# A change to a kernel

A Trainium2 kernel in raw Bass. Each change is traced through the code before it is run; then its result is given, and at the end why.

## The inputs

From the reference program:

~~~python
D_MODEL = 1024
BATCH = 1
SEQ = 256
DEPTH = 1
DEC_BATCH = 8
DEC_SEQ = 1
PAST_LEN = 2048
PAGE_SIZE = 128
N_Q_HEADS = 8
N_KV_HEADS = 2
HEAD_DIM = 64
GQA_GROUP = N_Q_HEADS // N_KV_HEADS
WINDOW = 128
ATTN_BLOCK = 128
ATTN_SCALE = HEAD_DIM ** -0.5
NUM_BUCKETS = 32
MAX_DISTANCE = 128
Q_WIDTH = N_Q_HEADS * HEAD_DIM
KV_WIDTH = N_KV_HEADS * HEAD_DIM
RW_HEADS = 8
RW_HEAD = 64
RW_WIDTH = RW_HEADS * RW_HEAD
DECAY_LORA = 64
AAA_LORA = 64
GATE_LORA = 128
RW_COLS = 3 * RW_WIDTH + DECAY_LORA + AAA_LORA + GATE_LORA
RW_SPLITS = (RW_WIDTH, 2 * RW_WIDTH, 3 * RW_WIDTH, 3 * RW_WIDTH + DECAY_LORA,
             3 * RW_WIDTH + DECAY_LORA + AAA_LORA)
IN_COLS = Q_WIDTH + 2 * KV_WIDTH + RW_COLS + 2 * D_MODEL
IN_SPLITS = (Q_WIDTH, Q_WIDTH + KV_WIDTH, Q_WIDTH + 2 * KV_WIDTH,
             Q_WIDTH + 2 * KV_WIDTH + RW_COLS, Q_WIDTH + 2 * KV_WIDTH + RW_COLS + D_MODEL)
N_EXPERTS = 32
TOP_K = 4
D_EXPERT = 1024
SWIGLU_LIMIT = 7.0
SWIGLU_ALPHA = 1.702
~~~

The reference program's inputs, by name, type and shape:

~~~text
x_prompt: float32 [1, 256, 1024]
x_sample: float32 [8, 1, 1024]
cache_k: float32 [1, 8, 128, 2, 64]
cache_v: float32 [1, 8, 128, 2, 64]
state_shift: float32 [1, 8, 1792]
state_wkv: float32 [1, 8, 8, 64, 64]
c_prompt: float32 [1, 1024]
c_sample: float32 [8, 1024]
t5_table: float32 [32, 8]
w_mod: float32 [1, 1024, 6144]
b_mod: float32 [1, 6144]
norm1: float32 [1, 1024]
w_in: float32 [1, 1024, 4608]
q_norm: float32 [1, 64]
k_norm: float32 [1, 64]
sinks: float32 [1, 8]
rw_mu: float32 [1, 1792]
rw_w0: float32 [1, 512]
rw_w_w2: float32 [1, 64, 512]
rw_a0: float32 [1, 512]
rw_w_a2: float32 [1, 64, 512]
rw_w_g2: float32 [1, 128, 512]
rw_k_k: float32 [1, 512]
rw_k_a: float32 [1, 512]
rw_r_k: float32 [1, 8, 64]
rw_gn_w: float32 [1, 512]
rw_gn_b: float32 [1, 512]
w_pa: float32 [1, 512, 1024]
w_pb: float32 [1, 512, 1024]
w_o: float32 [1, 1024, 1024]
norm2: float32 [1, 1024]
w_router: float32 [1, 1024, 32]
b_router: float32 [1, 32]
w1: float32 [1, 32, 1024, 2048]
b1: float32 [1, 32, 2048]
w2: float32 [1, 32, 1024, 1024]
b2: float32 [1, 32, 1024]
~~~

## The kernel

This version passes the check below. Parts that the changes do not touch are left out, as marked.

~~~python
from contextlib import ExitStack
import numpy as np
import concourse.bass as bass
from concourse import mybir
from concourse.alu_op_type import AluOpType as ALU
F32 = mybir.dt.float32
I32 = mybir.dt.int32
U32 = mybir.dt.uint32
ACT = mybir.ActivationFunctionType
AX = mybir.AxisListType
P = 128
D = 1024
KD = D // P
NP, NS = 256, 8
T = NP + NS
TILES = [(0, 128), (128, 128), (256, NS)]
HQ, HKV, HD, GQA = 8, 2, 64, 4
WINDOW = 128
KEYS = WINDOW + 1
RW = 1792
NCH = 20
CQ, CK, CV, CR = 0, 4, 5, 6
NE, FE, C = 32, 1024, 64
NF = FE // P
MAXR = -(-T // C)
CH = 64
NCHUNK = NP // CH
# ... lines 28 to 31 left out
LEVELS = [1, 2, 4, 8, 16, 32]
# ... lines 33 to 38 left out
K_HH = K_SL + 32
K_BB = K_HH + HQ
K_S4 = K_BB + NS
K_COLS = K_S4 + NE
# ... lines 43 to 50 left out
def constants():
# ... lines 52 to 67 left out
    half = NE // 2
# ... lines 69 to 86 left out
        self.engine, self.sem, self.count, self.base = engine, sem, 0, 0
# ... lines 88 to 91 left out
def build(nc, io):
    with ExitStack() as ctx:
        sem = Sems(nc, ctx)
# ... lines 95 to 97 left out
        RZ = ring[:, RZ_SLOT:6, :, :].rearrange("p a b c -> p (a b c)")
        cst = sb("cst", [P, K_COLS])
        PT = sb("PT", [P, NCH * T])
        arena = sb("arena", [P, 16 * T + HQ * 2 * P + 14 * T])
        SG, BM = arena[:, 0:16 * T], arena[:, 16 * T:16 * T + HQ * 2 * P]
        XM = arena[:, 16 * T + HQ * 2 * P:]
# ... lines 104 to 117 left out
        sinkc = sb("sinkc", [NS * HQ, 1])
# ... lines 119 to 135 left out
        PTv = PT[:, :].rearrange("p (a b) -> p a b", b=T)
# ... lines 137 to 142 left out
        vcr, Sx, kd, vr = (view(RZ, 10368, NS, P), view(RZ, 11392, P + 2 * NS)[0:NS * HQ], view(RZ, 12424, 2, T),
# ... lines 144 to 146 left out
        GG, ZR = view(PT, 6 * T, 4, T), view(PT, 10 * T, 4, NCHUNK, 2, CH)
        BON = SQ[:, 0:4, :]
        NR, KR = view(RZ, 0, 16, P), view(RZ, 2048, 16, P)
        ZU, Br, Kr = view(RZ, 4096, 16, P), view(RZ, 6144, 16, CH), view(RZ, 7168, 16, CH)
        Vr = view(SQf, 1056, 16, CH)
        X, XX = view(XM, 0, 16, CH), view(XM, 1024, 16, CH)
        Y = view(RZ, 8320, 16, CH)
        NM = [view(RZ, 9344, 16, CH), view(RZ, 13336, 16, CH)]
        XZW = view(RZ, 8320, 16, P)
# ... lines 156 to 160 left out
        kcT, kcr = view(RZ, 6176, NS, KEYS), view(SG, 3080, NS, P)
# ... lines 162 to 186 left out
        pTs, PSf, OS = view(XRf, 2048, NS * HQ), view(XRf, 2112, NS * HQ)[0:NS], view(XRf, 2176, NS, HQ)
# ... lines 188 to 193 left out
        ps = ctx.enter_context(nc.psum_tensor("ps", [P, 8, 512], F32))
        ID = cst[:, K_ID:K_ID + P]
        II = cst[:, K_II:K_II + P]
        BO = cst[:, K_BO:K_BO + P]
        ONE = cst[:, K_ONE:K_ONE + P]
        ext_d = nc.dram_tensor("bias_by_distance", [HQ, 384], F32, kind="Internal")
        rep_d = nc.dram_tensor("bias_rows", [HQ, P, 384], F32, kind="Internal")
        def par(name, i=0):
# ... lines 202 to 237 left out
        def a_end(what):
            i = [name for name, _ in a_order].index(what)
            return sum(n for _, n in a_order[:i + 1])
        def chunk_used(g):
            kind, _, j = stream[g]
            if kind == "win" and 5 <= j < 8:
                return sem["f_done"], 4 * (j - 4)
            if kind == "modA":
                return sem["mod_a_used"], j + 1
            if kind in ("mod", "win"):
                return sem["a_done"], a_end(f"{kind}{j}")
# ... lines 249 to 254 stand in the diff
            return x.rearrange("t (b p j) -> t b j p", b=2, j=2)
        block = ctx.enter_context(nc.Block())
        @block.sync
        def _(sp):
            sp.dma_start(cst[:, 0:K_FIRST], io["cst"][:, 0:K_FIRST]).then_inc(sem["ld_first"], 16)
            sp.dma_start(crow[0:1, :], io["c_prompt"]).then_inc(sem["ld_c"], 16)
# ... lines 261 to 265 left out
            for g, (kind, src, j) in enumerate(stream):
                slot = slots_of[g]
                if g == AFTER_RWKV[0]:
                    sp.wait_ge(sem["carry_evac"], 5)
# ... lines 270 to 281 left out
                if (kind, j) == ("win", 1):
                    sp.dma_start(cst[:, K_FIRST:K_COLS], io["cst"][:, K_FIRST:K_COLS]).then_inc(sem["ld_cst"], 16)
# ... lines 284 to 307 left out
            def load(first, e, h, c):
                slot, _ = place(h, c)
# ... lines 310 to 338 left out
        def _(pool):
# ... lines 340 to 343 left out
            pool.dma_start(ext_d.ap(), ext[0:HQ, :]).then_inc(sem["ext_out"], 16)
            pool.wait_ge(sem["ext_out"], 16)
            pool.wait_ge(sem["a_done"], a_end("qk"))
            pool.dma_start(rep_d.ap(), ext_d.ap().unsqueeze(1).broadcast_to([HQ, P, 384])).then_inc(sem["ext_out"], 16)
# ... lines 348 to 358 left out
            for hp in range(4):
                chain(pool.tensor_scalar(TM[:, hp, :], r[:, hp, :], par("rw_r_k", hp), None, ALU.mult))
# ... lines 361 to 363 left out
            def by_chunk(x):
                return x[:, :, 0:NP].rearrange("p h (c t) -> p h c t", t=CH)
            chain(pool.tensor_tensor(ZR[:, :, :, 0, :], by_chunk(NK), by_chunk(eM), ALU.mult))
            chain(pool.tensor_tensor(ZR[:, :, :, 1, :], by_chunk(r), by_chunk(eP), ALU.mult))
            chain(pool.tensor_tensor(Bh, Aa[:, :, 0:NP], eN, ALU.mult))
            chain(pool.tensor_tensor(Kh, k_mod[:, :, 0:NP], eN, ALU.mult))
            chain(pool.tensor_copy(pcol[:, :, :], by_chunk(eP)[:, :, :, CH - 1]))
            pool.wait_ge(sem["qk_ready"], 1)
            parity = BO[:, 0::64].unsqueeze(1).broadcast_to([P, 32, 2])
            for q, src in enumerate((NK[:, :, NP:T], dec[:, :, :], Aa[:, :, NP:T], k_mod[:, :, NP:T], r[:, :, NP:T], vv[:, :, NP:T])):
                out = EXP[:, q, :].rearrange("p (b i s) -> p i b s", i=4, s=2)
                for i in range(4):
                    ins = pool.tensor_tensor(out[:, i], src[:, i, :].unsqueeze(2).broadcast_to([P, NS, 2]),
                                             parity[:, 0:NS, :], ALU.mult)
                chain(ins)
            pool.sem_inc(sem["zr_ready"], 1)
            pool.wait_ge(sem["qk_ready"], 1)
            for vh in range(2):
                pool.dma_start(S0[64 * vh:64 * vh + 64, :, :], state_half(io["state_wkv"], vh)).then_inc(sem["ld_s0"], 16)
            pool.wait_ge(sem["kvrow_evac"], 1)
            pool.dma_start(io["k_prompt"], kvr[:, 0, :]).then_inc(sem["st_kv"], 16)
# ... lines 385 to 391 stand in the diff
                pool.wait_ge(sem["nr_ready"], 2)
                pool.wait_ge(sem["kr_ready"], 2)
                if i >= 2:
                    pool.wait_ge(sem["y_done"], 2 * i - 2)
                    pool.wait_ge(sem["x_ready"], 2)
                mask = cst[:, K_LV + 64 * i:K_LV + 64 * i + 64].unsqueeze(1).broadcast_to([P, 16, CH])
                pool.tensor_tensor(NM[i % 2], NR[:, :, 0:CH], mask, ALU.mult).then_inc(sem["nm_ready"], 1)
            pool.wait_ge(sem["smp_step"], 1)
            for vh in range(2):
                pool.dma_start(state_half(io["wkv_sample"], vh), S0[64 * vh:64 * vh + 64, :, :]).then_inc(sem["st_s"], 16)
# ... lines 402 to 413 left out
        def _(act):
# ... lines 415 to 432 left out
            def project(chunks, parts=range(4)):
                for j in chunks:
                    for s in parts:
                        cc = 4 * j + s
                        if cc < NCH:
                            act.copy(PTv[:, cc, :], group()).then_inc(sem["a_evac"], 1)
                        else:
                            act.activation(SGv[:, cc - NCH, :], group(), ACT.Tanh, scale=0.5).then_inc(sem["a_evac"], 1)
            def gates(b):
                act.wait_ge(sem["f_done"], b + 1)
                act.activation(SGv[:, b, :], ps[:, GATE_BANK[b], 0:T], ACT.Tanh, scale=0.5).then_inc(sem["f_evac"], 1)
            def mod_rows(j):
                act.copy(MR, group()[:, 0:P]).then_inc(sem["a_evac"], 1)
# ... lines 446 to 449 left out
            act.copy(MRA, ps[:, 0:4, 0:P]).then_inc(sem["mod_a_evac"], 1)
# ... lines 451 to 465 left out
            for i in range(4):
                act.wait_ge(sem["sh_t"], i + 1)
                w = min(512, RW - 512 * i)
                act.copy(ssr[0:9, 512 * i:512 * i + w], ps[0:9, 6 + i % 2, 0:w]).then_inc(sem["sh_evac"], 1)
# ... lines 470 to 473 left out
            for hp in range(4):
                act.activation(LD[:, hp, :], group(), ACT.Sigmoid, bias=par("rw_w0", hp)).then_inc(sem["a_evac"], 1)
            for hp in range(4):
                act.activation(Aa[:, hp, :], group(), ACT.Sigmoid, bias=par("rw_a0", hp)).then_inc(sem["a_evac"], 1)
            act.wait_ge(sem["sh_t"], 4)
            for hp in range(4):
                act.copy(GG[:, hp, :], group()).then_inc(sem["a_evac"], 1)
# ... lines 481 to 487 left out
            act.copy(kvr[0:NS, 1, :], ps[0:NS, 3, P:2 * P]).then_inc(sem["kvrow_evac"], 1)
# ... lines 489 to 494 left out
            act.activation(dec[:, :, :], LD[:, :, NP:T], ACT.Exp).then_inc(sem["decays"], 1)
# ... lines 496 to 502 left out
            def transposed(g4):
                for g in range(g4 // 2 + 1):
                    act.wait_ge(sem["att_pt"], (g4 if g4 < 2 else 2 * g4 - 2) + g + 1)
                    act.copy(pT[:, :, g, :], ps[:, 4 + g, :].rearrange("p (a b) -> p a b", b=P)).then_inc(sem["att_pte"], 1)
            gates(2)
            exponentials(0)
            gates(3)
            gates(4)
            transposed(0)
            exponentials(1)
            gates(5)
            transposed(1)
            exponentials(2)
            gates(6)
            gates(7)
            transposed(2)
            exponentials(3)
            gates(8)
            transposed(3)
# ... lines 522 to 540 stand in the diff
                act.copy(BON[:, hp, :], ps[:, hp, 0:T]).then_inc(sem["bon_evac"], 1)
            for i in range(8):
                mat, n = i // 2, i % 2
                dst = [ZU[:, 8 * n:8 * n + 8, 0:CH], Br[:, 8 * n:8 * n + 8, :], Kr[:, 8 * n:8 * n + 8, :],
                       Vr[:, 8 * n:8 * n + 8, :]][mat]
                act.wait_ge(sem["row_done"], i + 1)
                act.copy(dst, ps[:, i % 4, :].rearrange("p (a b) -> p a b", b=CH)).then_inc(sem["row_evac"], 1)
            gates(10)
            gates(11)
# ... lines 550 to 564 stand in the diff
            act.wait_ge(sem["wps_done"], 1)
            act.wait_ge(sem["g_ready"], NCHUNK)
            act.copy(wps, ps[:, 2, 0:4 * CH].rearrange("p (a b) -> p a b", b=CH)).then_inc(sem["carry_evac"], 1)
            act.wait_ge(sem["carry_evac"], 5)
            for s in range(2):
                dma(io["wkv_prompt"].rearrange("(hp s) v k -> s v hp k", s=2)[s],
# ... lines 571 to 579 left out
            act.copy(CX[:, 0:P], bank[:, 0:1].broadcast_to([P, P]))
            act.copy(CX[:, P:P + NS], bank[:, 1:9]).then_inc(sem["a_evac"], 1)
            act.wait_ge(sem["st_kv"], 64)
            for s in range(2):
                bank = group_bank()
                act.copy(pairs_apart(XR[0:9, 2, s * 512:s * 512 + 512]), pairs_read(bank[0:9, :])).then_inc(sem["a_evac"], 1)
# ... lines 586 to 592 left out
            act.copy(CL[0:NS, 1, :], bank[0:NS, NE:2 * NE]).then_inc(sem["a_evac"], 1)
            for k in range(KD):
                act.wait_ge(sem["x1_ready"], 2 * k + 1)
                act.mul(Z[:, k, 0:NP], XT[:, k, 0:NP], A1[:, k, 0:1]).then_inc(sem["zp_ready"], 1)
# ... lines 597 to 614 left out
            act.copy(XGR, ps[:, 0, :]).then_inc(sem["xr_evac"], 1)
            act.wait_ge(sem["xg_done"], 1)
            act.copy(XGf, ps[:, 5, :]).then_inc(sem["xg_evac"], 1)
            act.wait_ge(sem["gt_done"], 1)
            act.copy(GT, ps[:, 1, 0:T]).then_inc(sem["gt_evac"], 1)
            act.wait_ge(sem["rounds_ready"], 1)
            rounds = act.value_load(rounds_i[0:1, 0:1], min_val=1, max_val=MAXR)
            with act.Fori(0, rounds * NE) as i:
# ... lines 623 to 629 left out
                act.copy(XGR, ps[:, 0, :]).then_inc(sem["xr_evac"], 1)
# ... lines 631 to 633 left out
                act.copy(GT, ps[:, 1, 0:T]).then_inc(sem["gt_evac"], 1)
                act.wait_ge(sem["xg_done"], i + 2)
                act.copy(XGf, ps[:, 5, :]).then_inc(sem["xg_evac"], 1)
                act.wait_ge(sem["y2_done"], 2 * i + 2)
                act.copy(YS, ps[:, 4, :]).then_inc(sem["ys_evac"], 1)
            for n, (_, nt) in enumerate(TILES):
                act.wait_ge(sem["fin_done"], n + 1)
                act.copy(fin[0:nt, n, 0:512], ps[0:nt, 2 * n if n < 2 else 6, :]).then_inc(sem["fin_evac"], 1)
# ... lines 642 to 644 left out
        def _(pe):
# ... lines 646 to 677 left out
            tr(ps[:, 5, 0:NPAR], prow[0:NPAR, :], ID[0:NPAR, 0:NPAR]).then_inc(sem["setup_t"], 1)
# ... lines 679 to 700 left out
            def modulation_transposed(j):
                bank = group()
                pe.wait_ge(sem["a_evac"], a_end(f"mod{j}"))
                tr(bank[:, 0:P], MR, ID).then_inc(sem["a_done"], 1)
            step = [0]
            def gates(steps):
                for _ in range(steps):
                    b, k = divmod(step[0], KD)
                    step[0] += 1
                    w, s = ring[:, slots_of[STREAM_AT["win", 5 + b // 4]], :, :], b % 4
                    if k == 0:
                        weights("win", 5 + b // 4)
                        same = [c for c in range(b) if GATE_BANK[c] == GATE_BANK[b]]
                        if same:
                            pe.wait_ge(sem["f_evac"], same[-1] + 1)
                    last = mm(ps[:, GATE_BANK[b], 0:T], w[:, k, s * P:s * P + P], HT[:, k, :], start=(k == 0), stop=(k == KD - 1))
                    if k == KD - 1:
                        last.then_inc(sem["f_done"], 1)
# ... lines 719 to 762 left out
            for i in range(4):
                if i >= 2:
                    pe.wait_ge(sem["sh_evac"], i - 1)
                for c in range(4 * i, min(4 * i + 4, 14)):
                    last = tr(ps[0:9, 6 + i % 2, (c % 4) * P:(c % 4) * P + P], PTv[:, CR + c, NP - 1:T], ID)
                last.then_inc(sem["sh_t"], 1)
            gates(8)
# ... lines 770 to 781 left out
            for kv in range(HKV):
                mm(ps[:, kv, 0:T], II[64 * kv:64 * kv + 64, :], PTv[64 * kv:64 * kv + 64, CK, :],
                   start=True, stop=True).then_inc(sem["kvrow_done"], 1)
            for n, (t0, nt) in enumerate(TILES):
                tr(ps[0:nt, 2, n * P:n * P + P], PTv[:, CV, t0:t0 + nt], ID)
            for n, (t0, nt) in enumerate(TILES[1:]):
                last = tr(ps[0:nt, 3, n * P:n * P + P], PTv[:, CK, t0:t0 + nt], ID)
            last.then_inc(sem["kvrow_done"], 1)
            gates(12)
            pe.wait_ge(sem["kvrow_evac"], 1)
            for h in range(HQ):
# ... lines 793 to 799 stand in the diff
                for g in range(GQA):
                    h = GQA * kv + g
                    s = h % 2
                    last = mm(ps[:, 2 * (g4 % 2) + s, (g // 2) * J:(g // 2) * J + J],
                              PTv[64 * s:64 * s + 64, h // 2, n * P:n * P + P], kd[64 * s:64 * s + 64, kv, 0:J],
                              start=True, stop=True)
                last.then_inc(sem["att_s"], 1)
            def probabilities(g4):
                pe.wait_ge(sem["att_p"], g4 + 1)
                for jt in range(g4 // 2 + 1):
# ... lines 810 to 813 left out
                    for g in range(GQA):
                        last = tr(ps[:, 4 + jt, g * P:g * P + P], Pm[:, g, jt * P:jt * P + P], ID)
# ... lines 816 to 830 left out
            gates(20)
# ... lines 832 to 834 left out
            gates(12)
# ... lines 836 to 838 left out
            gates(12)
            probabilities(2)
            gates(1)
            values(2)
            gates(12)
            probabilities(3)
            gates(3)
            values(3)
# ... lines 847 to 862 stand in the diff
            modulation_transposed(9)
# ... lines 864 to 869 stand in the diff
                    pe.wait_ge(sem["bon_evac"], i + 1)
                else:
                    pe.wait_ge(sem["row_evac"], i - 3)
# ... lines 873 to 879 stand in the diff
                    last = tr(ps[:, i % 4, hp * P:hp * P + P], src, ID)
# ... lines 881 to 892 stand in the diff
                last = mm(ps[:, 4, b * HQ:b * HQ + HQ], vcr[:, b, :], pTs[:, b * HQ:b * HQ + HQ], start=False, stop=(b == NS - 1))
            last.then_inc(sem["smp_done"], 1)
            token_rows(6)
# ... lines 896 to 902 stand in the diff
            last.then_inc(sem["smp_done"], 1)
            gates(3)
# ... lines 905 to 912 stand in the diff
                    pe.wait_ge(sem["nr_ready"], 1)
                    pe.wait_ge(sem["kr_ready"], 1)
                for q, M in enumerate((Bh, Kh)):
                    for _, h, par in units[:16]:
                        s, hp, c = h % 2, h // 2, 2 * n + par
                        last = mm(ps[64 * par:64 * par + 64, 4 + 2 * q + s, hp * P:hp * P + P],
# ... lines 919 to 972 stand in the diff
            def head_chunk(bank, h, c):
                col = (h // 2) * 2 * CH + (c // 2) * CH
                s = h % 2
                return ps[64 * s:64 * s + 64, bank + c % 2, col:col + CH]
            def rows_of(M, h, c, lo, hi):
                return M[64 * (c % 2):64 * (c % 2) + 64, 8 * (c // 2) + h, lo:hi]
            for h, c in allu:
                last = mm(head_chunk(0, h, c), rows_of(XZW, h, c, 0, CH), rows_of(NR, h, c, CH, P), start=True, stop=True)
            last.then_inc(sem["carry_done"], 1)
            for h, c in allu:
                last = mm(head_chunk(4, h, c), rows_of(XZW, h, c, 0, CH), rows_of(Br, h, c, 0, CH), start=True, stop=True)
            last.then_inc(sem["carry_done"], 1)
            for h, c in allu:
                mm(head_chunk(2, h, c), rows_of(Br, h, c, 0, CH), rows_of(XZW, h, c, CH, P), start=True, stop=False)
# ... lines 987 to 990 left out
            for c in range(NCHUNK):
                if c:
                    pe.wait_ge(sem["g_ready"], c)
                    for h in range(HQ):
# ... lines 995 to 1015 left out
            pe.wait_ge(sem["carry_evac"], 5)
            pe.wait_ge(sem["ot_ready"], 1)
            pe.wait_ge(sem["soe_ready"], 1)
            mm(ps[:, 5, 0:32], SOE, cst[:, K_SL:K_SL + 32], start=True, stop=True).then_inc(sem["smp_o"], 1)
# ... lines 1020 to 1059 left out
            mm(bank[0:NS, NE:2 * NE], CX[:, P:P + NS], cst[:, K_S4:K_S4 + NE], start=True, stop=True).then_inc(sem["a_done"], 1)
# ... lines 1061 to 1109 left out
            mm(ps[:, 4, 128:160], cst[:, K_US:K_US + P], MSK[:, 0, :], start=True, stop=True).then_inc(sem["pos_done"], 1)
# ... lines 1111 to 1213 left out
        def _(dve):
            v = nc.vector
            chain = Chain(dve, sem["dve_chain"])
            def done(instruction, name, value):
                instruction.then_inc(sem[name], 1)
                dve.wait_ge(sem[name], value)
# ... lines 1220 to 1250 left out
            v.tensor_copy(tabx[0:NE, :].rearrange("p (b h) -> p b h", h=HQ), tab[:, :].unsqueeze(1).broadcast_to([NE, NS, HQ])).then_inc(sem["tab_ready"], 1)
# ... lines 1252 to 1254 left out
            v.tensor_copy(brow[:, 0:KEYS], ps[0:NS * HQ, 5, 256:256 + KEYS]).then_inc(sem["brow_ready"], 1)
# ... lines 1256 to 1258 left out
            def mix(lo, hi, order):
# ... lines 1260 to 1263 left out
                for i in order:
                    ins = v.scalar_tensor_tensor(out=XMv[:, i, :], in0=XMv[:, i, :], scalar=par("rw_mu", i), in1=PTv[:, CR + i, :],
# ... lines 1266 to 1279 left out
            for hp in range(4):
                ins = v.tensor_scalar(NK[:, hp, :], XMv[:, 4 + hp, :], par("rw_k_k", hp), None, ALU.mult)
            chain(ins)
            done(v.tensor_tensor(SQ[:, 0:4, :], NK, NK, ALU.mult), "kksq_ready", 1)
# ... lines 1284 to 1292 left out
            chain(v.tensor_tensor(DSX[:, :, 0:NS], modT[:, 24:32, 1:9], modT[:, 24:32, 0:1].broadcast_to([P, KD, NS]), ALU.subtract))
# ... lines 1294 to 1297 left out
            for hp in range(4):
                for c in range(NCHUNK):
                    ins = v.tensor_tensor_scan(out=CS[:, hp, c * CH:c * CH + CH], data0=ONE[:, 0:CH], data1=LD[:, hp, c * CH:c * CH + CH],
                                               initial=0.0, op0=ALU.mult, op1=ALU.add)
            done(ins, "cs_ready", 1)
            done(v.tensor_tensor(eM, CS, LD[:, :, 0:NP], ALU.subtract), "cs_ready", 2)
            dve.wait_ge(sem["a_evac"], a_end("rate"))
            for hp in range(4):
                ins = v.tensor_scalar(TM[:, hp, :], Aa[:, hp, :], 1.0, par("rw_k_a", hp), ALU.subtract, ALU.mult)
# ... lines 1307 to 1313 stand in the diff
                ins = v.tensor_copy(Qz[rows].rearrange("p (b x) -> p b x", x=72)[:, :, 4 * kv:4 * kv + 4].rearrange("p b (j s) -> p s j b", s=2),
                                    ps[rows, 2:4, 16 * kv:16 * kv + 16].rearrange("p s (j b) -> p s j b", b=NS))
                if kv:
                    done(ins, "qs_evac", 1)
                else:
                    chain(ins)
# ... lines 1320 to 1323 left out
            def att_out(g4):
                n, kv = g4 // 2, g4 % 2
                dve.wait_ge(sem["att_o"], g4 + 1)
                done(v.tensor_copy(OA[:, 2 * kv:2 * kv + 2, n * P:n * P + P],
                                   ps[:, 6, 0:2 * P].rearrange("p (a b) -> p a b", b=P)), "att_oe", g4 + 1)
            for g4 in range(4):
# ... lines 1330 to 1339 left out
                chain(v.tensor_reduce(st[:, 0:4], Pm[:, :, 0:J], AX.X, ALU.max))
                chain(v.tensor_tensor(st[:, 0:4], st[:, 0:4], sinkb[:, heads], ALU.max))
                chain(v.tensor_scalar(st[:, 4:8], st[:, 0:4], -1.0, None, ALU.mult))
                done(v.tensor_tensor(st[:, 12:16], sinkb[:, heads], st[:, 4:8], ALU.add), "att_max", g4 + 1)
# ... lines 1344 to 1348 left out
                done(v.tensor_tensor(Pm[:, :, 0:J], Pm[:, :, 0:J], st[:, 8:12].unsqueeze(2).broadcast_to([P, 4, J]), ALU.mult),
# ... lines 1350 to 1352 left out
            mx, nmx, sm, es = st[0:64, 40:41], st[0:64, 41:42], st[0:64, 42:43], st[0:64, 43:44]
            chain(v.tensor_tensor(Sx[:, P + NS:P + 2 * NS], sinkb[0:64, :], cst[0:64, K_HH:K_HH + HQ], ALU.mult))
            chain(v.tensor_reduce(sinkc[:, 0:1], Sx[:, P + NS:P + 2 * NS], AX.X, ALU.add))
            dve.wait_ge(sem["smp_done"], 1)
            chain(v.tensor_tensor(Sx[:, 0:KEYS], ps[0:64, 6, 0:KEYS], brow[:, 0:KEYS], ALU.add))
# ... lines 1358 to 1382 stand in the diff
            for kv in range(HKV):
                for s in range(2):
# ... lines 1385 to 1391 stand in the diff
            done(v.tensor_tensor(SOE.rearrange("p (g v) -> p g v", v=32), so.unsqueeze(1).broadcast_to([P, 4, 32]),
                                 cst[:, K_HM:K_HM + 4].unsqueeze(2).broadcast_to([P, 4, 32]), ALU.mult), "soe_ready", 1)
            dve.wait_ge(sem["bon_evac"], 4)
            chain(v.tensor_tensor(BON, BON, vv, ALU.mult))
            M2 = cst[:, K_M2:K_M2 + P].unsqueeze(1).broadcast_to([P, 8, P])
            for n in range(2):
                for q, (M, name) in enumerate(((NR, "nr_ready"), (KR, "kr_ready"))):
                    dve.wait_ge(sem["ab_done"], 2 * n + q + 1)
                    src = ps[:, 4 + 2 * q:6 + 2 * q, :].rearrange("p s (h c) -> p s h c", c=P)
                    done(v.tensor_tensor(M[:, 8 * n:8 * n + 8, :].rearrange("p (h s) c -> p s h c", s=2), src,
                                         M2.rearrange("p (h s) c -> p s h c", s=2), ALU.mult), name, n + 1)
            mask = cst[:, K_LV:K_LV + 64].unsqueeze(1).broadcast_to([P, 16, CH])
            done(v.tensor_tensor(NM[0], NR[:, :, 0:CH], mask, ALU.mult), "nm0_ready", 1)
            Ib = II[:, 0:CH].unsqueeze(1).broadcast_to([P, 8, CH])
# ... lines 1406 to 1423 stand in the diff
            for q in range(2):
                R_ = ZR[:, :, q::2, 1, :]
                done(v.tensor_tensor(R_, chunks(q), R_, ALU.add), "dr_ready", q + 1)
            dve.wait_ge(sem["carry_done"], 2)
            for q in range(2):
                done(v.tensor_tensor(MC[:, :, q::2, :], chunks(4 + q), II[:, 0:CH].unsqueeze(1).broadcast_to([P, 8, CH]).rearrange(
                    "p (a b) c -> p a b c", b=2), ALU.add), "mc_ready", q + 1)
            dve.wait_ge(sem["carry_evac"], 4)
            for c in range(NCHUNK):
# ... lines 1433 to 1437 left out
                done(v.tensor_tensor(G, src, pcol[:, :, c:c + 1].broadcast_to([P, 4, CH]), ALU.mult), "g_ready", c + 1)
            dve.wait_ge(sem["o_done"], NCHUNK)
            OTc = OT[:, :, 0:NP].rearrange("p h (c t) -> p h c t", t=CH)
            for q in range(2):
                chain(v.tensor_copy(OTc[:, :, q::2, :], chunks(4 + q)))
            for c in range(1, NCHUNK):
                src = ps[:, 6 if c < 3 else 3, (c - 1) % 2 * 256:(c - 1) % 2 * 256 + 256].rearrange("p (h k) -> p h k", k=CH)
                ins = v.tensor_tensor(OTc[:, :, c, :], src, OTc[:, :, c, :], ALU.add)
                if c == NCHUNK - 1:
                    done(ins, "ot_ready", 1)
# ... lines 1448 to 1486 left out
            for k in range(KD):
# ... lines 1488 to 1490 left out
                v.scalar_tensor_tensor(out=XT[:, k, 0:NP], in0=src[:, 0:NP], scalar=modT[:, 16 + k, 0:1],
                                       in1=XT[:, k, 0:NP], op0=ALU.mult, op1=ALU.add).then_inc(sem["x1_ready"], 1)
                done(v.tensor_tensor(XT[:, k, NP:T], XT[:, k, NP:T], x1s, ALU.add), "x1_ready", 2 * k + 2)
                v.tensor_tensor(Z[:, k, NP:T], XT[:, k, NP:T], A1[:, k, 1:9], ALU.mult).then_inc(sem["zs_ready"], 1)
# ... lines 1495 to 1507 left out
            def tiles(step):
                for n, (_, nt) in enumerate(TILES):
                    ins = step(n, nt)
# ... lines 1511 to 1519 left out
            v.tensor_tensor(LG[:, :, :], LG[:, :, :], mx8[:, :, 0:1].broadcast_to([P, 3, NE]), ALU.subtract).then_inc(sem["top_ready"], 1)
            dve.wait_ge(sem["h2r_done"], 3)
            for s in range(2):
                for b in range(2):
                    lo = b * 2 * P
# ... lines 1525 to 1640 left out
    for name, shape, _ in OUTS:
# ... lines 1642 to 1645 left out
~~~

## The check

Each version is built for the chip and then run in the instruction-level simulator with its race detector on. The run must end, and the outputs must be finite and agree with the reference within bounds. A version can fail by a data race, a semaphore race, a deadlock, NaN or inf, wrong values, a read of memory that it has not written, or a refusal by the build. The simulator fills memory that was never written with NaN and refuses most reads of bytes that still belong to an earlier tile. The race detector takes semaphore waits and drains, with what follows from them, as order. Queue order serves between TensorE's matmuls and transposes, except in the row-tile case below; on another engine it does not order a compute instruction's write after an earlier compute instruction's read, whatever the distance. It also counts as data races, when nothing orders them, two engines on one PSUM bank and 32-partition quadrant, reads included; two matmuls from different row tiles of one tiling mode into one bank and quadrant; and two Pool instructions in which different Q7 cores both read or both write the same 16 partitions, the cores being counted from each operand's start partition. A wait on an engine's compute instruction covers its earlier compute instructions. Most reads of SBUF or PSUM bytes last written under another tensor's name are refused, padding included.

## Change 1, to the kernel above

~~~diff
--- before.py
+++ after.py
@@ -249,6 +249,8 @@
             if kind == "wo":
                 return sem["wo_done"], KD
             return sem["pab_done"], KD if kind == "pa" else 2 * KD
+        def by_group(x):
+            return x.rearrange("p (g s d) k -> p s g (d k)", s=2, d=2)
         def pairs_apart(x):
             return x.rearrange("t (b j p) -> t b j p", b=2, j=2)
         def pairs_read(x):
@@ -385,7 +387,7 @@
             pool.dma_start(io["v_prompt"], vr[:, 1, :]).then_inc(sem["st_kv"], 16)
             pool.dma_start(io["k_sample"][:, WINDOW - 1, :], kvr[0:NS, 1, :]).then_inc(sem["st_kv"], 16)
             pool.dma_start(io["v_sample"][:, WINDOW - 1, :], vr[0:NS, 2, :]).then_inc(sem["st_kv"], 16)
-            pool.wait_ge(sem["vec_evac"], 3)
+            pool.wait_ge(sem["smp_evac"], 4)
             pool.wait_ge(sem["att_max"], 4)
             pool.tensor_tensor(T2, over_keys(VEC[:, 5, 0:32]), over_values(3), ALU.mult).then_inc(sem["smp_part"], 1)
             for i in range(1, len(LEVELS)):
@@ -522,19 +524,19 @@
             gates(9)
             act.wait_ge(sem["qk_ready"], 1)
             act.wait_ge(sem["zr_ready"], 1)
-            act.wait_ge(sem["kc_done"], 1)
+            act.wait_ge(sem["smp_in"], 2)
             act.copy(kcT[:, :, 0:P], ps[:, 4:6, :].rearrange("p a (b c) -> p (a b) c", c=P))
-            act.copy(kcT[:, :, P], PTv[:, CK, NP:T]).then_inc(sem["kc_evac"], 1)
-            act.wait_ge(sem["vec_done"], 1)
-            act.copy(VEC[:, 0:5, :], ps[:, 7, 0:5 * CH].rearrange("p (a b) -> p a b", b=CH)).then_inc(sem["vec_evac"], 1)
+            act.copy(kcT[:, :, P], PTv[:, CK, NP:T]).then_inc(sem["smp_evac"], 1)
+            act.wait_ge(sem["smp_in"], 3)
+            act.copy(VEC[:, 0:5, :], ps[:, 7, 0:5 * CH].rearrange("p (a b) -> p a b", b=CH)).then_inc(sem["smp_evac"], 1)
             for vh in range(2):
                 act.copy(VEC[64 * vh:64 * vh + 64, 5, 0:32],
-                         ps[64 * vh:64 * vh + 64, 7, 5 * CH + 32 * vh:5 * CH + 32 * vh + 32]).then_inc(sem["vec_evac"], 1)
+                         ps[64 * vh:64 * vh + 64, 7, 5 * CH + 32 * vh:5 * CH + 32 * vh + 32]).then_inc(sem["smp_evac"], 1)
             mod_rows(9)
             mod_columns(9)
             for hp in range(4):
                 if hp == 2:
-                    act.wait_ge(sem["smp_max"], 1)
+                    act.wait_ge(sem["smp_att"], 1)
                     act.activation(Sx[:, 0:KEYS], Sx[:, 0:KEYS], ACT.Exp, bias=st[0:64, 41:42], accum_out=st[0:64, 42:43]).then_inc(sem["smp_exp"], 1)
                     act.activation(st[0:64, 43:44], st[0:64, 43:44], ACT.Exp).then_inc(sem["smp_exp"], 1)
                 act.wait_ge(sem["bon_done"], hp + 1)
@@ -550,15 +552,19 @@
             for i in range(1, len(LEVELS)):
                 for n in range(2):
                     act.wait_ge(sem["y_done"], 2 * i + n + 1)
-                    act.copy(Y[:, 8 * n:8 * n + 8, :], ps[:, 4 * n, :].rearrange("p (a b) -> p a b", b=CH)).then_inc(sem["y_evac"], 1)
+                    act.copy(by_group(Y[:, 8 * n:8 * n + 8, :]),
+                             ps[:, 4 * n:4 * n + 2, 0:256].rearrange("p s (g k) -> p s g k", g=2)).then_inc(sem["y_evac"], 1)
             gates(12)
             for n in range(2):
                 act.wait_ge(sem["u0_done"], n + 1)
-                act.copy(ZU[:, 8 * n:8 * n + 8, CH:P], ps[:, 3 + 4 * n, :].rearrange("p (a b) -> p a b", b=CH)).then_inc(sem["u0_evac"], 1)
+                for s in range(2):
+                    ins = act.copy(ZU[:, 8 * n:8 * n + 8, CH:P].rearrange("p (g s d) k -> p s g d k", s=2, d=2)[:, s],
+                                   ps[:, 4 * n + 3 - 2 * s, 0:256].rearrange("p (g d k) -> p g d k", g=2, d=2))
+                ins.then_inc(sem["u0_evac"], 1)
             for n in range(2):
                 act.wait_ge(sem["xzw_done"], n + 1)
-                act.copy(XZW[:, 8 * n:8 * n + 8, :],
-                         ps[:, 4 * n:4 * n + 2, :].rearrange("p a b -> p (a b)").rearrange("p (a b) -> p a b", b=P)).then_inc(sem["carry_evac"], 1)
+                act.copy(by_group(XZW[:, 8 * n:8 * n + 8, :]),
+                         ps[:, 4 * n:4 * n + 2, :].rearrange("p s (g k) -> p s g k", g=2)).then_inc(sem["carry_evac"], 1)
             act.wait_ge(sem["carry_done"], 3)
             for q in range(2):
                 act.copy(N0[:, :, q::2, :], ps[:, 2 + q, :].rearrange("p (h c k) -> p h c k", c=2, k=CH)).then_inc(sem["carry_evac"], 1)
@@ -793,7 +799,7 @@
                 s = h % 2
                 last = mm(ps[:, 2 + s, NS * (h // 2):NS * (h // 2) + NS], II[64 * s:64 * s + 64, :], PTv[64 * s:64 * s + 64, h // 2, NP:T],
                           start=True, stop=True)
-            last.then_inc(sem["qs_done"], 1)
+            last.then_inc(sem["smp_in"], 1)
             def scores(g4):
                 n, kv = g4 // 2, g4 % 2
                 J = P if n == 0 else 2 * P
@@ -847,16 +853,16 @@
             pe.wait_ge(sem["ld_kc"], 16)
             for b in range(NS):
                 last = tr(ps[:, 4 + b // 4, (b % 4) * P:(b % 4) * P + P], kcr[:, b, :], ID)
-            last.then_inc(sem["kc_done"], 1)
+            last.then_inc(sem["smp_in"], 1)
             pe.wait_ge(sem["zr_ready"], 1)
             pe.wait_ge(sem["f_evac"], 10)
             for q in range(6):
                 for vh in range(2):
                     last = mm(ps[64 * vh:64 * vh + 64, 7, q * CH:q * CH + CH], EXP[:, q, :], II[:, 0:CH], start=True, stop=True)
-            last.then_inc(sem["vec_done"], 1)
+            last.then_inc(sem["smp_in"], 1)
             modulation(9)
             pe.wait_ge(sem["att_oe"], 4)
-            pe.wait_ge(sem["kc_evac"], 1)
+            pe.wait_ge(sem["smp_evac"], 1)
             for b in range(NS):
                 last = mm(ps[0:64, 6, 0:KEYS], Qz[:, 64 * b:64 * b + 64], kcT[:, b, :], start=(b == 0), stop=(b == NS - 1))
             last.then_inc(sem["smp_done"], 1)
@@ -864,6 +870,8 @@
             pe.wait_ge(sem["a_evac"], a_end("modT9"))
             for hp in range(4):
                 mm(ps[:, hp, 0:T], BO, TM[:, hp, :], start=True, stop=True).then_inc(sem["bon_done"], 1)
+            def other(h, par):
+                return 1 - par if h // 2 % 2 else par
             def token_rows(i):
                 mat, n = i // 2, i % 2
                 if i < 4:
@@ -873,7 +881,8 @@
                 for hp in range(4):
                     if mat == 0:
                         for par in range(2):
-                            last = mm(ps[64 * par:64 * par + 64, i % 4, hp * P:hp * P + P], ZR[:, hp, 2 * n + par, 0, :], ID,
+                            q = other(2 * hp, par)
+                            last = mm(ps[64 * q:64 * q + 64, i % 4, hp * P:hp * P + P], ZR[:, hp, 2 * n + par, 0, :], ID,
                                       start=True, stop=True)
                         continue
                     src = [Bh[:, hp, n * P:n * P + P], Kh[:, hp, n * P:n * P + P], XMv[:, 8 + hp, n * P:n * P + P]][mat - 1]
@@ -881,12 +890,12 @@
                 last.then_inc(sem["row_done"], 1)
             token_rows(0)
             token_rows(1)
-            pe.wait_ge(sem["smp_att"], 1)
+            pe.wait_ge(sem["smp_att"], 2)
             tr(ps[:, 5, 0:64], Sx[:, 0:P], ID[0:64, 0:64])
             tr(ps[0:NS, 5, 64:128], Sx[:, P + NS:P + 2 * NS], ID[0:64, 0:64]).then_inc(sem["smp_done"], 1)
             for i in range(2, 6):
                 token_rows(i)
-            pe.wait_ge(sem["smp_att"], 2)
+            pe.wait_ge(sem["smp_att"], 3)
             pe.wait_ge(sem["ld_vc"], 16)
             mm(ps[:, 4, 0:NS * HQ], vr[0:NS, 2, :], PSf, start=True, stop=False)
             for b in range(NS):
@@ -896,7 +905,7 @@
             token_rows(7)
             pe.wait_ge(sem["row_evac"], 8)
             gates(8)
-            pe.wait_ge(sem["smp_att"], 3)
+            pe.wait_ge(sem["smp_att"], 4)
             for kv in range(HKV):
                 last = mm(ps[:, 5 + kv, 0:32].rearrange("p (a b) -> p a b", b=4), II[64 * kv:64 * kv + 64, :],
                           OS[64 * kv:64 * kv + 64, :, 4 * kv:4 * kv + 4], start=True, stop=True)
@@ -905,8 +914,14 @@
             units = [(n, h, par) for n in range(2) for h in range(HQ) for par in range(2)]
             def half(x, par):
                 return x[64 * par:64 * par + 64]
-            pe.wait_ge(sem["vec_evac"], 3)
-            pe.wait_ge(sem["smp_oe"], 1)
+            quads = [(h + d, par) for h in (0, 1, 4, 5) for d in (0, 2) for par in range(2)]
+            def in_group(h):
+                return 2 * (h // 4) + h % 2
+            def group_out(to, n, h, lo):
+                col = lo + in_group(h) * CH
+                return ps[64 * to:64 * to + 64, 4 * n + h // 2 % 2, col:col + CH]
+            pe.wait_ge(sem["smp_evac"], 4)
+            pe.wait_ge(sem["smp_att"], 5)
             for n in range(2):
                 if n:
                     gates(4)
@@ -919,54 +934,59 @@
                                   M[64 * s:64 * s + 64, hp, c * CH:c * CH + CH],
                                   ZR[64 * s:64 * s + 64, hp, c, :, :].rearrange("p a b -> p (a b)"), start=True, stop=True)
                     last.then_inc(sem["ab_done"], 1)
-            for i in range(len(LEVELS)):
-                if i == 0:
-                    gates(4)
-                    pe.wait_ge(sem["nm0_ready"], 1)
-                else:
-                    gates(1)
-                    pe.wait_ge(sem["nm_ready"], i)
+            gates(4)
+            pe.wait_ge(sem["nm0_ready"], 1)
+            pe.wait_ge(sem["row_evac"], 8)
+            pe.wait_ge(sem["nr_ready"], 2)
+            pe.wait_ge(sem["kr_ready"], 2)
+            for n in range(2):
+                for h, par in quads:
+                    u = 8 * n + h
+                    if other(h, par) != par:
+                        mm(group_out(1 - par, n, h, 0), II[64 * par:64 * par + 64, 0:CH], half(NM[0], par)[:, u, :], start=True, stop=True)
+                    last = mm(ps[64 * par:64 * par + 64, 4 * n, h * CH:h * CH + CH], half(NM[0], par)[:, u, :], II[64 * par:64 * par + 64, 0:CH],
+                              start=True, stop=True)
+                last.then_inc(sem["y_done"], 1)
+            for i in range(1, len(LEVELS)):
+                gates(1)
+                pe.wait_ge(sem["nm_ready"], i)
                 for n in range(2):
-                    if i == 0:
-                        pe.wait_ge(sem["row_evac"], 8)
-                        pe.wait_ge(sem["nr_ready"], 2)
-                        pe.wait_ge(sem["kr_ready"], 2)
-                    else:
-                        pe.wait_ge(sem["x_ready"], 2 * (i - 1) + n + 1)
-                    for _, h, par in units[:16]:
-                        u = 8 * n + h
-                        rhs = II[64 * par:64 * par + 64, 0:CH] if i == 0 else half(X, par)[:, u, :]
-                        last = mm(ps[64 * par:64 * par + 64, 4 * n, h * CH:h * CH + CH], half(NM[i % 2], par)[:, u, :], rhs,
-                                  start=True, stop=True)
+                    pe.wait_ge(sem["x_ready"], 2 * (i - 1) + n + 1)
+                    if i == 1:
+                        pe.wait_ge(sem["xx_ready"], n + 1)
+                    for h, par in quads:
+                        u, q = 8 * n + h, other(h, par)
+                        last = mm(group_out(q, n, h, 0), half(NM[i % 2], par)[:, u, :], half(X, par)[:, u, :], start=True, stop=True)
                     last.then_inc(sem["y_done"], 1)
-                if i == 0:
-                    continue
                 for n in range(2):
                     pe.wait_ge(sem["y_evac"], 2 * (i - 1) + n + 1)
+                    pe.wait_ge(sem["xx_ready"], 2 * (i - 1) + n + 1)
                     if i < len(LEVELS) - 1:
-                        for _, h, par in units[:16]:
-                            u = 8 * n + h
-                            last = mm(ps[64 * par:64 * par + 64, 4 * n + 1, h * CH:h * CH + CH], half(XX, par)[:, u, :],
-                                      half(Y, par)[:, u, :], start=True, stop=True)
-                    for _, h, par in units[:16]:
-                        u = 8 * n + h
-                        last = mm(ps[64 * par:64 * par + 64, 4 * n + 2, h * CH:h * CH + CH], half(Y, par)[:, u, :],
-                                  half(XX, par)[:, u, :], start=True, stop=True)
+                        for h, par in quads:
+                            u, q = 8 * n + h, other(h, par)
+                            last = mm(group_out(par, n, h, 256), half(XX, q)[:, u, :], half(Y, q)[:, u, :], start=True, stop=True)
+                        last.then_inc(sem["d_done"], 1)
+                    for h, par in quads:
+                        u, q = 8 * n + h, other(h, par)
+                        last = mm(ps[64 * q:64 * q + 64, 4 * n + 2, h * CH:h * CH + CH], half(Y, q)[:, u, :],
+                                  half(XX, q)[:, u, :], start=True, stop=True)
                     last.then_inc(sem["dx_done"], 1)
             pe.wait_ge(sem["f_evac"], GATES)
             for n in range(2):
-                for _, h, par in units[:16]:
-                    u = 8 * n + h
-                    last = mm(ps[64 * par:64 * par + 64, 3 + 4 * n, h * CH:h * CH + CH], half(KR, par)[:, u, 0:CH],
+                for h, par in quads:
+                    u, q = 8 * n + h, other(h, par)
+                    col = in_group(h) * CH
+                    last = mm(ps[64 * q:64 * q + 64, 4 * n + (1 if q != par else 3), col:col + CH], half(KR, par)[:, u, 0:CH],
                               half(Vr, par)[:, u, :], start=True, stop=True)
                 last.then_inc(sem["u0_done"], 1)
             for n in range(2):
-                pe.wait_ge(sem["x_ready"], 2 * (len(LEVELS) - 1) + n + 1)
+                pe.wait_ge(sem["xx_ready"], 2 * (len(LEVELS) - 1) + n + 1)
                 pe.wait_ge(sem["u0_evac"], n + 1)
-                for _, h, par in units[:16]:
-                    u = 8 * n + h
-                    last = mm(ps[64 * par:64 * par + 64, 4 * n + h // 4, (h % 4) * P:(h % 4) * P + P], half(XX, par)[:, u, :],
-                              half(ZU, par)[:, u, :], start=True, stop=True)
+                for h, par in quads:
+                    u, q = 8 * n + h, other(h, par)
+                    col = in_group(h) * P
+                    last = mm(ps[64 * par:64 * par + 64, 4 * n + h // 2 % 2, col:col + P], half(XX, q)[:, u, :],
+                              half(ZU, q)[:, u, :], start=True, stop=True)
                 last.then_inc(sem["xzw_done"], 1)
             pe.wait_ge(sem["carry_evac"], 2)
             allu = [(h, c) for h in range(HQ) for c in range(NCHUNK)]
@@ -1307,7 +1327,7 @@
             chain(ins)
             chain(v.scalar_tensor_tensor(out=k_mod, in0=TM, scalar=1.0, in1=k_mod, op0=ALU.add, op1=ALU.mult))
             done(v.scalar_tensor_tensor(out=Aa, in0=NK, scalar=-1.0, in1=Aa, op0=ALU.mult, op1=ALU.mult), "kmod_ready", 1)
-            dve.wait_ge(sem["qs_done"], 1)
+            dve.wait_ge(sem["smp_in"], 1)
             dve.wait_ge(sem["qz_zero"], 1)
             for kv in range(HKV):
                 rows = slice(64 * kv, 64 * kv + 64)
@@ -1358,25 +1378,25 @@
             chain(v.tensor_reduce(mx, Sx[:, 0:KEYS], AX.X, ALU.max))
             chain(v.tensor_scalar(mx, mx, sinkc[:, 0:1], None, ALU.max))
             chain(v.tensor_scalar(nmx, mx, -1.0, None, ALU.mult))
-            done(v.tensor_scalar(es, mx, -1.0, sinkc[:, 0:1], ALU.mult, ALU.add), "smp_max", 1)
-            dve.wait_ge(sem["vec_evac"], 3)
+            done(v.tensor_scalar(es, mx, -1.0, sinkc[:, 0:1], ALU.mult, ALU.add), "smp_att", 1)
+            dve.wait_ge(sem["smp_evac"], 4)
             dve.wait_ge(sem["ld_s0"], 32)
             chain(v.tensor_tensor(T1, S0, over_values(0), ALU.mult))
             dve.wait_ge(sem["smp_exp"], 2)
             chain(v.tensor_tensor(sm, sm, es, ALU.add))
             chain(v.reciprocal(sm, sm))
             chain(v.tensor_scalar(Sx[:, 0:KEYS], Sx[:, 0:KEYS], sm, None, ALU.mult))
-            done(v.tensor_scalar(Sx[:, P + NS:P + 2 * NS], cst[0:64, K_BB:K_BB + NS], Sx[:, P:P + 1], None, ALU.mult), "smp_att", 1)
+            done(v.tensor_scalar(Sx[:, P + NS:P + 2 * NS], cst[0:64, K_BB:K_BB + NS], Sx[:, P:P + 1], None, ALU.mult), "smp_att", 2)
             chain(v.tensor_reduce(sa, T1, AX.X, ALU.add))
             chain(v.tensor_tensor(S0, S0, over_values(1), ALU.mult))
             dve.wait_ge(sem["smp_done"], 2)
             chain(v.tensor_copy(pTs, ps[:, 5, 0:64]))
-            done(v.tensor_copy(PSf, ps[0:NS, 5, 64:128]), "smp_att", 2)
+            done(v.tensor_copy(PSf, ps[0:NS, 5, 64:128]), "smp_att", 3)
             dve.wait_ge(sem["smp_part"], 1)
             chain(v.tensor_tensor(S0, S0, T2, ALU.add))
             chain(v.tensor_tensor(T1, over_keys(sa), over_values(2), ALU.mult))
             dve.wait_ge(sem["smp_done"], 3)
-            done(v.tensor_copy(OS[:, :, :], ps[:, 4, 0:64].rearrange("p (a b) -> p a b", b=HQ)), "smp_att", 3)
+            done(v.tensor_copy(OS[:, :, :], ps[:, 4, 0:64].rearrange("p (a b) -> p a b", b=HQ)), "smp_att", 4)
             done(v.tensor_tensor(S0, S0, T1, ALU.add), "smp_step", 1)
             chain(v.tensor_tensor(T1, S0, over_values(4), ALU.mult))
             dve.wait_ge(sem["smp_done"], 4)
@@ -1385,7 +1405,7 @@
                     src = ps[64 * s:64 * s + 64, 5 + kv, 0:32].rearrange("p (b j s) -> p s j b", j=2, s=2)[:, s]
                     ins = v.tensor_copy(OA[64 * s:64 * s + 64, 2 * kv:2 * kv + 2, NP:T], src)
                     if kv and s:
-                        done(ins, "smp_oe", 1)
+                        done(ins, "smp_att", 5)
                     else:
                         chain(ins)
             chain(v.tensor_reduce(so, T1, AX.X, ALU.add))
@@ -1406,18 +1426,31 @@
             def bank(i):
                 return ps[:, i, :].rearrange("p (a b) -> p a b", b=CH)
             dve.wait_ge(sem["row_evac"], 8)
+            I2 = II[:, 0:CH].unsqueeze(1).broadcast_to([P, 2, CH])
             for n in range(2):
                 hs = slice(8 * n, 8 * n + 8)
-                chain(v.tensor_tensor(XX[:, hs, :], NM[0][:, hs, :], Ib, ALU.add))
+                for g in range(2):
+                    u = 8 * n + 4 * g
+                    chain(v.tensor_tensor(XX[:, u:u + 2, :], NM[0][:, u:u + 2, :], I2, ALU.add))
                 dve.wait_ge(sem["y_done"], n + 1)
                 done(v.tensor_tensor(X[:, hs, :], bank(4 * n), Ib, ALU.add), "x_ready", n + 1)
+                for g in range(2):
+                    u = 8 * n + 4 * g + 2
+                    ins = v.tensor_tensor(XX[:, u:u + 2, :], bank(4 * n + 1)[:, 2 * g:2 * g + 2, :], I2, ALU.add)
+                    if g:
+                        done(ins, "xx_ready", n + 1)
+                    else:
+                        chain(ins)
             for i in range(1, len(LEVELS)):
                 for n in range(2):
                     hs = slice(8 * n, 8 * n + 8)
+                    if i < len(LEVELS) - 1:
+                        dve.wait_ge(sem["d_done"], 2 * (i - 1) + n + 1)
+                        Xg = by_group(X[:, hs, :])
+                        done(v.tensor_tensor(Xg, ps[:, 4 * n:4 * n + 2, 256:512].rearrange("p s (g k) -> p s g k", g=2), Xg, ALU.add),
+                             "x_ready", 2 * i + n + 1)
                     dve.wait_ge(sem["dx_done"], 2 * (i - 1) + n + 1)
-                    if i < len(LEVELS) - 1:
-                        chain(v.tensor_tensor(X[:, hs, :], bank(4 * n + 1), X[:, hs, :], ALU.add))
-                    done(v.tensor_tensor(XX[:, hs, :], bank(4 * n + 2), XX[:, hs, :], ALU.add), "x_ready", 2 * i + n + 1)
+                    done(v.tensor_tensor(XX[:, hs, :], bank(4 * n + 2), XX[:, hs, :], ALU.add), "xx_ready", 2 * i + n + 1)
             def chunks(b):
                 return ps[:, b, :].rearrange("p (h c k) -> p h c k", c=2, k=CH)
             dve.wait_ge(sem["carry_done"], 1)
~~~

### Trace

1. Hunks in order.
- `by_group`: view helper, head index 4g+2s+d to (s, g, (d k)).
- Pool: `vec_evac` 3 becomes `smp_evac` 4.
- ACT: `kc_done`/`vec_done` become `smp_in` 2/3; `kc_evac` plus `vec_evac` become `smp_evac` 1 to 4; `smp_max` becomes `smp_att` 1.
- ACT: Y copied from banks 4n, 4n+1, columns 0:256; U0 from banks 4n+3 and 4n+1; XZW in grouped order.
- PE: `qs_done`, `kc_done`, `vec_done` become `smp_in`; `token_rows` mat 0 writes half `other`; `smp_att` waits rise by one; `quads`, `group_out`; levels, U0 and XZW rewritten, with `d_done` and `xx_ready`.
- DVE: `smp_att` numbered 1 to 5; XX built partly from bank 4n+1; X and XX updates get separate semaphores.

2. Do the merged semaphores have one meaning per value? `smp_in` is incremented only on PE: the Qs matmul (1), the kc transpose (2), the EXP matmul (3). DVE waits for 1, ACT for 2 and 3. `smp_evac` rises only on ACT: kcT (1), VEC 0:5 (2), two VEC halves (3, 4). PE waits for 1; Pool, DVE and PE wait for 4, as 1+3 requires. `smp_att` rises only on DVE in the order es, Sx tail, PSf, OS, OA: 1 to 5. ACT's Exp waits for 1, PE for 2, 3, 4, 5, each before the same reads as formerly. One incrementing engine per semaphore and increasing waits leave no second increment able to meet them. No wait moved, so no new cycle there.

3. Where does each unit live? `other(h, par)` is 1-par for h in {2,3,6,7}, else par. X, NM, KR, Vr and the final XZW stay in half par; XX, Y and ZU go to half q. `token_rows` mat 0 uses `other(2 * hp, par)`; heads 2hp and 2hp+1 share h//2 = hp, so both land in q, and the two par values fill both halves. `ZU[..., 0:CH]` is thus in half q, and fully written.

4. Level 0. `quads` visits heads 0,2,1,3,4,6,5,7, both halves. For h=2, par=0: II[0:64] as stationary and NM[0] as moving gives NM, into half 1, bank 4n+1, column 0 (in_group(2)=0); h=3, 6, 7 take 64, 128, 192. The other matmul gives NM transposed into half par, bank 4n, column 64h. DVE: `bank(4 * n + 1)[:, 2 * g:2 * g + 2, :]` with g=0 is heads 2,3, with g=1 heads 6,7, stored at u=8n+4g+2. Heads 0,1,4,5 come from NM directly. XX is complete before `xx_ready` n+1.

5. Do different row tiles meet in one bank and quadrant? Bank 4n: row par to half par. Bank 4n+1: row par to half 1-par. For D, row tile q goes to half par: bank 4n has q=par, bank 4n+1 has row q to half 1-q. U0 in bank 4n+1 is par to 1-par, in 4n+3 par to par. XZW repeats D's mapping. DX in bank 4n+2 is q to q. Every bank keeps one row tile per half through the phase, so the crossed tiles never share a quadrant.

6. Level i≥1 values. Y = NM^T X to half q; D = XX^T Y to half par, columns 256 upward; DX = Y^T XX to half q at column 64h. The stationary and moving operands of each share a half. `by_group` gives s=h//2%2 (the bank), g=h//4, d=h%2; the PSUM column is 2g+d units of 64, equal to `in_group`. For XZW the unit is 128, k=256, full 512 columns. U0: `4 * n + 3 - 2 * s` reads bank 4n+3 for s=0 and 4n+1 for s=1, as written. Merging (d k) is contiguous in X, Y and XZW; ZU, sliced CH:P, keeps d and k apart. Three free dimensions appear already in the NR masks and N0 copies, and one PSUM input per DVE instruction is kept.

7. Counts. `x_ready`: 1,2 at level 0, then 2i+n+1 through i=4, ending at 10. PE waits 2(i-1)+n+1: at i=1, 1 and 2; i=3, 5 and 6; i=5, 9 and 10. `d_done`: 8 increments, and the last DVE wait is 2·3+2=8. `xx_ready` ends at 12; XZW waits for 11 and 12. `y_done` is 2i+n+1 and `y_evac` 2(i-1)+n+1, matched. All reachable.

8. Hazards in the levels. D writes banks 4n and 4n+1 which ACT reads for Y: `pe.wait_ge(sem["y_evac"], ...)` precedes. The next Y overwrites after DVE read columns 256:512: `x_ready` covers. At i=1 bank 4n+1 was read for XX: `xx_ready` n+1 covers. DX into bank 4n+2 waits for the previous XX update. DVE overwrites X after `d_done`, later on PE than Y's reads of X; XX after `dx_done`. Pool's NM[0] rewrite at i=2 waits for `y_done` 2 and `x_ready` 2; DVE's direct NM[0] reads come before `x_ready`, PE's before `y_done` 2. U0 into bank 4n+1 follows the last `y_evac`; bank 3/7 follows `f_evac` GATES. XZW waits for `u0_evac`, so bank 4n+1 is drained.

9. Can bank 1 at level 0 still hold a gate? Banks 4 to 7 are cleared by `nr_ready` 2 and `kr_ready` 2, rows by `row_evac` 8. Printed gate steps before step 80 sum 8+12+20+12+12+1+12+3=80, so gate 10 is steps 80 to 87, gate 11 is 88 to 95 and gate 12 starts at 96. Gates 10 and 11 precede the level-0 writes, and no explicit `f_evac` wait stands between. Their `GATE_BANK` entries are not printed. The neighbouring `ab` phase uses 4 to 7 and old level 0 used bank 0, leaving 1, 2 or 3. Bank 3 for gates 11 and 12 would make step 96 wait on `f_evac` 12. Only an entry of 1 would collide; no printed line shows it.

10. New names: `d_done`, `xx_ready`, `smp_in` and `smp_evac` get no declaration in the diff; how `Sems` makes names is left out. Net semaphore count falls by three.

11. Weighing: layout, counts, row tiles and ordering all close on printed lines. The riskiest new access is the level-0 write to bank 4n+1; for bank 5 it closes with `pe.wait_ge(sem["kr_ready"], 2)`, for bank 1 with `row_evac` 8 apart from the unprinted gate banks. The forecast is a pass, with a PSUM conflict as the remaining possibility.

Verdict before the run: it passes the check (chance of passing: 81 in 100).

### Result

The version passed the check. It also gave the right result on a Trainium2 chip.

## Why change 1 passed

A near version failed with a data race:

~~~text
PsumBankConflict: PSUM bank conflict (core 0): PE WRITE(ps) and the earlier DVE READ(ps) both use PSUM bank 1, partitions 64-95, and nothing orders them: the earlier instruction is DVE instruction #164 and engine PE is only synchronized with DVE instructions through #163.
Prior Instruction I-4469 : DVE TensorTensor wait:S[x_ready]>=1 out=[dt.float32@arena_set+7424:[[9968, 128], [1, 128]]] in=[dt.float32@ps_set+512:[[4096, 128], [1, 128]], dt.float32@cst_set+256:[[1525, 128], [0, 2], [1, 64]]] op=AluOpType.add  update:S[dve_chain]++1
[cut]
~~~

From that version to this one:

~~~diff
--- before.py
+++ after.py
@@ -953,4 +953,6 @@
                 for n in range(2):
                     pe.wait_ge(sem["x_ready"], 2 * (i - 1) + n + 1)
+                    if i == 1:
+                        pe.wait_ge(sem["xx_ready"], n + 1)
                     for h, par in quads:
                         u, q = 8 * n + h, other(h, par)
~~~

The place that could most easily break is the first use of bank 4n+1 by level 1. At level 0, DVE raises `x_ready` to n+1 when X is built from bank 4n, and only then reads `bank(4 * n + 1)` twice for XX. At i=1, PE's wait on `x_ready` 2(i-1)+n+1 = n+1 therefore leaves both reads open, while `group_out(q, n, h, 0)` writes heads 2, 3, 6 and 7 into that bank. The line that closes it is `pe.wait_ge(sem["xx_ready"], n + 1)` under `if i == 1:`, since `xx_ready` rises with the second read.

The near version lacks only that wait. Its message names DVE instruction #164, an add reading 128 columns from ps+512, which is bank 1, and updating `dve_chain`: the g=0 read at n=0. PE was synchronized only through #163, likely the X add that raises `x_ready` to 1. The PE instruction is cut off; it is likely the matmul of head 2, par 0, the first in `quads` to reach bank 1, writing half 1, which fits partitions 64-95.

The message gives the deciding rule, with the printed check: two engines on one bank and quadrant need an order. The PSUM page states it for the chip too. The near version on a chip: not run. From i=2 on, `x_ready` itself follows those reads on DVE.

The trace in hindsight. Step 8 decided it: "At i=1 bank 4n+1 was read for XX: `xx_ready` n+1 covers", exactly the line the near version lacks. Step 11 ranked the level-0 write to that bank as riskier, whereas the near version's fault is at level 1. Step 9 rested on the unprinted `GATE_BANK`, and step 10 on the unprinted `Sems`; the clean check settles both, finding no level-0 conflict with gates 10 and 11 and no fault from the four undeclared names.

To carry over. When one semaphore is split so that an early increment releases a consumer sooner, list the producer's later reads of every PSUM bank the consumer then writes. The first trip needs its own check, because its reads may come after the early increment although later trips read before it.
